# A change to a kernel

A Trainium2 kernel in Tile. Each change is traced through the code before it is run; then its result is given, and at the end why.

## The inputs

From the reference program:

~~~python
D_MODEL = 1024
BATCH = 1
SEQ = 256
DEPTH = 4
N_MIXERS = 4
N_HEADS = 8
HEAD_DIM = D_MODEL // N_HEADS
D_FF = 4 * D_MODEL
ROPE_THETA = 10000.0
NORM_EPS = 1e-6
NEG_INF = -1e30
NSA_KV_GROUPS = 2
NSA_HEADS_PER_GROUP = N_HEADS // NSA_KV_GROUPS
NSA_CMP_BLOCK = 32
NSA_CMP_STRIDE = 16
NSA_SEL_BLOCK = 64
NSA_SEL_TOPK = 16
NSA_WINDOW = 512
NSA_QBLOCK = 64
NSA_FORCE_BONUS = 1000.0
NSA_IN_DIM = N_HEADS * HEAD_DIM + 6 * NSA_KV_GROUPS * HEAD_DIM + 3 * N_HEADS
SB_QBLOCK = 128
CONV_WIDTH = 31
MOBA_BLOCK = 256
MOBA_TOPK = 3
MOBA_QBLOCK = 32
N_NSA = (DEPTH + 3) // 4
N_SB = (DEPTH + 2) // 4
N_CONV = (DEPTH + 1) // 4
N_MOBA = DEPTH // 4
kernel_name = 'hybrid_nsa_stickbreak_conformer_moba_trunk'
_drawn_inputs = setup_inputs
def setup_inputs(seed: int = 0) -> dict:
    key = jax.random.key(seed)
    keys = iter(jax.random.split(key, 32))
    def w(shape, fan_in):
        return jax.random.normal(next(keys), shape, jnp.float32) * (fan_in ** -0.5)
    def gain(shape):
        return 1.0 + 0.05 * jax.random.normal(next(keys), shape, jnp.float32)
    def small(shape, s):
        return s * jax.random.normal(next(keys), shape, jnp.float32)
    D, DH, L = D_MODEL, HEAD_DIM, NSA_CMP_BLOCK
    return {
        'x': jax.random.normal(next(keys), (BATCH, SEQ, D), jnp.float32),
        'attn_norm': gain((DEPTH, D)),
        'mlp_norm': gain((DEPTH, D)),
        'mlp_w_up': w((DEPTH, D, D_FF), D),
        'mlp_w_down': w((DEPTH, D_FF, D), D_FF),
        'nsa_w_in': w((N_NSA, D, NSA_IN_DIM), D),
        'nsa_q_norm': gain((N_NSA, DH)),
        'nsa_k_norm': gain((N_NSA, 3, DH)),
        'nsa_cmp_pos': small((N_NSA, 2, L, DH), 0.1),
        'nsa_w_cmp': w((N_NSA, 2, L, DH, DH), L * DH),
        'nsa_w_out': w((N_NSA, N_HEADS * DH, D), N_HEADS * DH),
        'sb_w_in': w((N_SB, D, 3 * N_HEADS * DH), D),
        'sb_w_out': w((N_SB, N_HEADS * DH, D), N_HEADS * DH),
        'conv_w_in': w((N_CONV, D, 2 * D), D),
        'conv_dw_w': w((N_CONV, CONV_WIDTH, D), CONV_WIDTH),
        'conv_dw_b': small((N_CONV, D), 0.02),
        'conv_ln_g': gain((N_CONV, D)),
        'conv_ln_b': small((N_CONV, D), 0.02),
        'conv_w_out': w((N_CONV, D, D), D),
        'moba_w_in': w((N_MOBA, D, 3 * N_HEADS * DH), D),
        'moba_q_norm': gain((N_MOBA, DH)),
        'moba_k_norm': gain((N_MOBA, DH)),
        'moba_w_out': w((N_MOBA, N_HEADS * DH, D), N_HEADS * DH),
    }
def setup_inputs(seed=0):
    import zlib
    import numpy as np
    out = dict(_drawn_inputs(seed))
    spreads = {}
    factors = {'nsa_q_norm': 3.948,
     'nsa_k_norm': 4.259,
     'conv_dw_b': 4.145,
     'conv_ln_g': 3.298,
     'conv_ln_b': 8.0,
     'moba_q_norm': 8.0,
     'moba_k_norm': 8.0}
    for name, (base, spread) in spreads.items():
        noise = np.random.default_rng([zlib.crc32(name.encode()), seed]).standard_normal(out[name].shape)
        drawn = base * np.exp(spread * noise) if base else spread * noise
        out[name] = __import__('jax').numpy.asarray(drawn.astype(out[name].dtype))
    for name, factor in factors.items():
        out[name] = (out[name] * factor).astype(out[name].dtype)
    return out
~~~

## The kernel

This version passes the check below. Parts that the changes do not touch are left out, as marked.

~~~python
import math
from contextlib import ExitStack
import numpy as np
import concourse.bass as bass
import concourse.tile as tile
from concourse import mybir
from concourse._compat import with_exitstack
F32 = mybir.dt.float32
F32R = mybir.dt.float32r
AF = mybir.ActivationFunctionType
ALU = mybir.AluOpType
AX = mybir.AxisListType
P = 128
S = 256
D = 1024
NT = S // P
KT = D // P
DFF = 4096
NH = 8
DH = 128
EPS = 1e-6
SCALE = DH ** -0.5
NEG = -1e30
CW = 31
NEG_SUM = -1e20
CU = 288
SUMS = ((0, 1, 2, 3), (4, 5), (6, 7))
CONV_PLAN = (
    (("stack", 0),),
# ... lines 30 to 43 stand in the diff
    [("kc", 0), ("kc", 1), ("vc", 0), ("vc", 1)],
    [("ks", 0), ("ks", 1), ("kw", 0), ("kw", 1)],
    [("q", 0), ("q", 1), ("q", 2), ("q", 3)],
    [("vs", 0), ("vw", 0), ("gates", 0)],
    [("vs", 1), ("vw", 1), ("q", 4)],
    [("q", 5), ("q", 6), ("q", 7)],
)
NSA_BASE = {"q": 0, "kc": 1024, "vc": 1280, "ks": 1536, "vs": 1792, "kw": 2048, "vw": 2304, "gates": 2560}
class Norm:
    pass
@with_exitstack
def trunk(ctx: ExitStack, tc: tile.TileContext, A: dict, out: bass.AP):
    nc = tc.nc
    const = ctx.enter_context(tc.tile_pool(name="const", bufs=1))
    rawp = ctx.enter_context(tc.tile_pool(name="rawp", bufs=3))
    hlp = ctx.enter_context(tc.tile_pool(name="hlp", bufs=8))
    act = ctx.enter_context(tc.tile_pool(name="act", bufs=2))
    sm = ctx.enter_context(tc.tile_pool(name="sm", bufs=4))
    ps = ctx.enter_context(tc.tile_pool(name="ps", bufs=2, space=bass.MemoryType.PSUM))
    def bank(tag, name):
        return ps.tile([P, 512], F32, tag=tag, bufs=4 if tag == "B" else 2, name=name)
    def start_norm(i):
        n = Norm()
        n.g = gains[:, i]
# ... lines 68 to 70 left out
    def split(hi, lo, src):
        a = nc.scalar.copy(hi, src)
        return a, nc.vector.tensor_sub(lo, src, hi.bitcast(F32))
    def prep(n, m):
# ... lines 75 to 77 left out
        nc.vector.scalar_tensor_tensor(lo, xr[:, m], n.g[:, m:m + 1], hi.bitcast(F32), op0=ALU.mult, op1=ALU.subtract)
# ... lines 79 to 84 left out
    def token_stats(n, tag):
        o = bank(tag, "ms")
# ... lines 87 to 92 left out
    def finish(m, o, n, scale=None):
        if scale is not None:
# ... lines 95 to 102 left out
        return [r[:, t:t + 1] for t in range(NT)]
    def broadcast_rows(dst, cols, tag):
        o = bank(tag, "bc")
        for t in range(NT):
            nc.tensor.matmul(o[:, t * P:(t + 1) * P], lhsT=cols[t].to_broadcast([P, P]), rhs=ident, start=t == 0,
                             stop=t == NT - 1, skip_group_check=True)
        if dst is None:
            return o
        nc.scalar.copy(dst, o[:, :S])
    def piece(src, n, parts, before=None):
        raw = rawp.tile([P, 2048], F32, tag="raw", name="raw")
        w = n // parts
        if before is None:
# ... lines 116 to 134 stand in the diff
                    views.append((wh[:, k * width:(k + 1) * width], wl[:, k * width:(k + 1) * width]))
        return views
    def mm3(o, aT, kt, t, w, first, last):
        wh, wl = w
# ... lines 139 to 147 stand in the diff
    def proj_T(aT, v, fs):
        os_ = [bank("B", "projT") for f in fs]
        for kt in range(KT):
            for o, f in zip(os_, fs):
                c = slice(f * P, (f + 1) * P)
                nc.tensor.matmul(o, lhsT=v[kt][0][:, c], rhs=aT[:, kt], start=kt == 0, stop=False)
                nc.tensor.matmul(o[:, :S], lhsT=v[kt][1][:, c], rhs=aT[:, kt, 0], start=False, stop=kt == KT - 1)
        return os_
    def mm3_T(o, w, aT, kt, first, last):
        wh, wl = w
        nc.tensor.matmul(o, lhsT=wh, rhs=aT[:, kt, 0], start=first, stop=False, skip_group_check=True)
        nc.tensor.matmul(o, lhsT=wh, rhs=aT[:, kt, 1], start=False, stop=False, skip_group_check=True)
        nc.tensor.matmul(o, lhsT=wl, rhs=aT[:, kt, 0], start=False, stop=last, skip_group_check=True)
    class Acc:
        def __init__(self):
            self.b = {}
        def add(self, m, w, aT, kt, first, last):
            if m // 2 not in self.b:
                self.b[m // 2] = bank("AC"[m // 4], f"acc{m // 2}")
            fs = slice(m * P, (m + 1) * P)
            mm3_T(self.tile(m), (w[0][:, fs], w[1][:, fs]), aT, kt, first and m % 2 == 0, last)
        def tile(self, m):
            return self.b[m // 2][:, (m % 2) * S:(m % 2 + 1) * S]
    class Out:
        def __init__(self, aT, w, n, early=4):
            self.aT, self.n = aT, n
            self.w, self.src = [], w
# ... lines 175 to 177 left out
        def load(self, parts):
            for i in parts:
                self.w += piece(self.src[:, i * 2048:(i + 1) * 2048], 2048, 2)
        def go(self, kts, ms):
            last = KT - 1 in kts
            pairs = [(m, kt) for m in ms for kt in kts] if last else [(m, kt) for kt in kts for m in ms]
            for m, kt in pairs:
                self.acc.add(m, self.w[kt], self.aT, kt, kt == 0, kt == KT - 1)
                if kt == KT - 1:
                    finish(m, self.acc.tile(m), self.n)
    def mlp(i, n, nxt_i, side=None):
        with tc.tile_pool(name=f"mlp{i}", bufs=2) as mp:
# ... lines 190 to 192 left out
            final = nxt_i is None
            nxt = None if final else start_norm(nxt_i)
            if final:
                rows = {}
                xs = [mp.tile([P, D], F32, tag=f"xs{t}", bufs=1, name=f"xs{t}") for t in range(NT)]
                rinv = sm.tile([P, NT], F32, tag="rinv", name="rinv")
            else:
                rinv = mp.tile([P, S], F32, tag="rinv", bufs=1, name="rinv")
            def stats():
                if final:
                    token_stats(n, "B")
                    nc.vector.reciprocal(rinv, n.me)
                    for t in range(NT):
                        for c in range(2):
                            pt = bank("B", "xt")
                            for k in range(4):
                                nc.tensor.transpose(pt[:, k * P:(k + 1) * P], xr[:, 4 * c + k, t * P:(t + 1) * P],
                                                    ident)
                            nc.scalar.copy(xs[t][:, c * 512:(c + 1) * 512], pt)
                else:
                    o = bank("B", "ms")
# ... lines 214 to 216 left out
            def up(j):
                v = col_chunk(A[f"up{i}"], j * 4096, 512)
                s = mp.tile([P, 4, S], F32, tag="s", name="s")
                os_ = []
                for f in range(4):
# ... lines 222 to 225 left out
                    nc.scalar.copy(b, o[:, S:])
                    nc.vector.tensor_add(s[:, f], o[:, :S], b)
                q = mp.tile([P, 4, S], F32, tag="q", name="q")
                nc.vector.scalar_tensor_tensor(q, s, 0.0, s, op0=ALU.max, op1=ALU.mult)
# ... lines 230 to 233 left out
            def down(j):
                w = []
                for h in range(2):
                    w += piece(A[f"down{i}"][:, (2 * j + h) * 2048:(2 * j + h + 1) * 2048], 2048, 2)
                u = uTs.pop(j)
                if final:
                    for h in range(2):
                        sl = slice(h * 512, (h + 1) * 512)
                        for t in range(NT):
                            if j == 0:
                                rows[t, h] = bank("AC"[h], f"dn{t}{h}")
# ... lines 245 to 247 left out
                            if j == 7:
                                nc.vector.scalar_tensor_tensor(xs[t][:, sl], rows[t, h], rinv[:, t:t + 1], xs[t][:, sl],
                                                               op0=ALU.mult, op1=ALU.add)
                                nc.sync.dma_start(out[t * P:(t + 1) * P, sl], xs[t][:, sl])
                    return
                pairs = [(m, k) for m in range(KT) for k in range(4)] if j == 7 else \
                    [(m, k) for k in range(4) for m in range(KT)]
                for m, k in pairs:
                    acc.add(m, w[k], u, k, j == 0 and k == 0, j == 7 and k == 3)
                    if j == 7 and k == 3:
                        finish(m, acc.tile(m), nxt, rinv)
            for j in range(9):
                if j < 8:
                    up(j)
                if j == 1:
                    stats()
                if j >= 1:
                    down(j - 1)
# ... lines 266 to 272 stand in the diff
            nc.sync.dma_start(g[:, i], bass.AP(tensor=a.tensor, offset=a.offset, ap=[[0, P], [DH, n], [1, DH]]))
        cs = st[:, 1024:].rearrange("p (t q i d) -> p t q i d", t=NT, q=2, i=2)
# ... lines 275 to 282 stand in the diff
    def head_scale(pool, v, nh, me, dst):
        sq = pool.tile([P, 4, DH], F32, tag="t2", bufs=3, name="sq")
        nc.scalar.activation(sq[:, :nh], v, AF.Square)
        ss = sm.tile([P, 4], F32, tag="ss", name="ss")
        nc.vector.tensor_reduce(ss[:, :nh], sq[:, :nh], axis=AX.X, op=ALU.add)
# ... lines 288 to 294 stand in the diff
            nc.vector.tensor_tensor(m1[:, :nh], v, g1, op=ALU.mult)
            nc.vector.tensor_tensor(m2[:, :nh].rearrange("p h (a b) -> p h a b", b=64), swapped(src, nh),
                                    g2.rearrange("p h (a b) -> p h a b", b=64), op=ALU.mult)
        else:
            for i in range(2):
                h2 = slice(2 * i, 2 * i + 2)
                nc.vector.tensor_tensor(m1[:, h2], v[:, h2], g1[i], op=ALU.mult)
                nc.vector.tensor_tensor(m2[:, h2].rearrange("p h (a b) -> p h a b", b=64),
                                        swapped(src[:, 2 * i * DH:], 2),
                                        g2[i].rearrange("p h (a b) -> p h a b", b=64), op=ALU.mult)
        nc.vector.tensor_add(m1[:, :nh], m1[:, :nh], m2[:, :nh])
        return m1
    def normed(pool, src, nh, me):
        rs = sm.tile([P, 4], F32, tag="rs4", name="rs4")
        v = src.rearrange("p (h d) -> p h d", d=DH)
        head_scale(pool, v, nh, me, rs[:, :nh])
        qn = pool.tile([P, 4 * DH], F32, tag="t2", bufs=3, name="qn")
        nc.vector.tensor_tensor(qn[:, :nh * DH].rearrange("p (h d) -> p h d", d=DH), v,
                                rs[:, :nh, None].to_broadcast([P, nh, DH]), op=ALU.mult)
        return qn[:, :nh * DH]
    def head_eps(n):
        got = []
        for t in range(NT):
            e = sm.tile([P, 1], F32, tag="heps", name="heps")
            nc.vector.tensor_scalar(e, n.me[:, t:t + 1], DH * EPS, None, op0=ALU.mult)
            got.append(e)
        return got
    def nsa(n, first):
        aT = n.xT
        nxt = start_norm(4)
        with tc.tile_pool(name="nsa", bufs=1) as sp:
            G = sp.tile([P, NT, 2, 4, DH], F32, name="G")
# ... lines 327 to 336 left out
            vcmp = sp.tile([32, DH], F32, name="vcmp")
            nc.vector.memset(kcat[:, :, 256:288], 0.0)
            nc.vector.memset(vcmp, 0.0)
            oT = act.tile([P, KT, 2, NT, P], F32R, tag="aT", name="oT")
            with tc.tile_pool(name="nsw", bufs=2) as wp:
                he, rx, nrx = [], [], []
                def stats():
                    token_stats(n, "B")
                    he.extend(head_eps(n))
                    rx.extend(rstd(n))
                    for t in range(NT):
                        r_ = sm.tile([P, 1], F32, tag="nrx", name="nrx")
# ... lines 349 to 359 stand in the diff
                    nc.vector.tensor_scalar(nrq[:, t, h0:h0 + nh], rq[:, t, h0:h0 + nh], -1.0, None, op0=ALU.mult)
                    r = rope(wp, src, nh, G[:, t, 0, 0:1].to_broadcast([P, nh, DH]),
# ... lines 362 to 376 stand in the diff
                        ts_ = slice(t * P, (t + 1) * P)
                        if not he:
                            stats()
                        if ci == 0:
                            kn = normed(wp, o[:, :256], 2, he[t])
                            r = rope(wp, kn, 2, G[:, t, 0, 1:2].to_broadcast([P, 2, DH]),
                                     G[:, t, 1, 1:2].to_broadcast([P, 2, DH]))
                            vc = wp.tile([P, 2, DH], F32, tag="vc", name="vc")
                            nc.scalar.mul(vc, o[:, 256:].rearrange("p (a b) -> p a b", b=P), rx[t])
                            transpose_to([(kcT[:, 0, :, ts_], (0, 2)), (kcT[:, 1, :, ts_], (2, 4))],
                                         [r[:, 0], r[:, 1], vc[:, 0], vc[:, 1]])
                        elif ci == 1:
                            kn = normed(wp, o, 4, he[t])
                            g1, g2 = ([G[:, t, i, 2 + k:3 + k].to_broadcast([P, 2, DH]) for k in range(2)]
                                      for i in range(2))
                            r = rope(wp, kn, 4, g1, g2, True)
# ... lines 393 to 395 left out
                        elif ci == 2:
                            queries(t, o, 0, 4)
                        elif ci == 5:
                            queries(t, o[:, :384], 5, 3)
                        else:
                            g = ci - 3
                            nc.scalar.mul(vv[:, t, :, g], o[:, :256].rearrange("p (a b) -> p a b", b=P), rx[t])
                            if ci == 3:
                                gt = wp.tile([P, 24], F32, tag="gt", name="gt")
                                nc.scalar.activation(gt, o[:, 256:280], AF.Exp, scale=nrx[t])
                                nc.vector.tensor_scalar(gt, gt, 1.0, None, op0=ALU.add)
                                nc.vector.reciprocal(gates[:, t].rearrange("p a b -> p (a b)"), gt)
                            else:
                                queries(t, o[:, 256:384], 4, 1)
# ... lines 410 to 415 stand in the diff
                        win = wp.tile([P, 960], F32, tag="win", bufs=1, name="win").rearrange(
                            "p (l g n) -> p l g n", g=2, n=15)
                        kc = kcT[:, kv]
                        for g in range(2):
                            src = bass.AP(tensor=kc.tensor, offset=kc.offset + g * S,
                                          ap=[kc.ap[0], [1, 32], [16, 15]])
                            nc.vector.tensor_tensor(win[:, :, g], src,
                                                    posT[:, kv, :, None].to_broadcast([P, 32, 15]), op=ALU.add)
                        pc = bank("B", "pc")
                        for hf in range(2):
                            raw = rawp.tile([P, 2048], F32, tag="raw", name="rawc")
                            nc.sync.dma_start(raw, A["nsa_cmp"][:, kv, hf * 2048:(hf + 1) * 2048])
                            for l in range(16):
                                ll = hf * 16 + l
# ... lines 430 to 435 stand in the diff
                            nc.tensor.transpose(pt[:, :30], kk[:30], ident[:30, :30])
                            for g in range(2):
                                nc.scalar.copy(kcat[:, g, 256:286], pt[:, :30])
                        else:
                            nc.scalar.copy(vcmp[:30], pc[:30, :DH])
                def scores(h, t):
                    g = h // 4
                    w = (1 + t) * P
                    q = qT[:, h, t * P:(t + 1) * P]
                    r_, nr = rq[:, t, h:h + 1], nrq[:, t, h:h + 1]
                    mx = sm.tile([P, 3], F32, tag="mx", name="mx")
                    if t == 0:
                        s0 = bank("B", "sc")
                        nc.tensor.matmul(s0[:, 256:288], lhsT=identr, rhs=mk[:, P + 32 * g:][:, :32],
                                         start=True, stop=False, skip_group_check=True)
                        nc.tensor.matmul(s0[:, :256], lhsT=identr, rhs=diag2, start=False, stop=False,
# ... lines 452 to 456 left out
                        views = [s0[:, :P], s0[:, P:256], s0[:, 256:288]]
                    else:
                        kb = kcat[:, g]
                        views = []
                        for br in range(2):
                            s0 = bank("B", f"sc{br}")
                            nc.tensor.matmul(s0[:, P:256], lhsT=identr, rhs=mk[:, :P], start=True, stop=False,
                                             skip_group_check=True)
                            if br == 0:
                                nc.tensor.matmul(s0[:, 256:288], lhsT=identr, rhs=mk[:, P + 64 + 32 * g:][:, :32],
# ... lines 467 to 475 left out
                            views.append(s0[:, :256])
                        views.append(cmp_view)
                    nc.vector.tensor_reduce(mx[:, 2:3], views[2], axis=AX.X, op=ALU.max)
                    nm = sm.tile([P, 3], F32, tag="nm", name="nm")
                    nc.vector.tensor_scalar(nm, mx, NEG_SUM, nr, op0=ALU.max, op1=ALU.mult)
                    pr = wp.tile([P, 544], F32, tag="pr", bufs=4, name="pr")
                    sums = sm.tile([P, 3], F32, tag="sums", name="sums")
                    for br, (a, b) in enumerate(((0, w), (w, 2 * w), (2 * w, 2 * w + 32))):
                        nc.scalar.activation(pr[:, a:b], views[br], AF.Exp, bias=nm[:, br:br + 1], scale=r_,
                                             accum_out=sums[:, br:br + 1])
                    co = sm.tile([P, 3], F32, tag="co", name="co")
                    nc.vector.tensor_scalar(co, sums, 1e-30, None, op0=ALU.max)
# ... lines 488 to 490 left out
                    nc.vector.tensor_tensor(v, v, co[:, 0:2, None].to_broadcast([P, 2, w]), op=ALU.mult)
                    nc.vector.tensor_scalar(pr[:, 2 * w:2 * w + 32], pr[:, 2 * w:2 * w + 32], co[:, 2:3], None,
                                            op0=ALU.mult)
                    return pr
                def mix(h, t, pr):
                    g = h // 4
                    nb = 1 + t
                    w = nb * P
                    pp = bank("C", "pp")
                    for i in range(2 * nb):
                        nc.tensor.transpose(pp[:, i * P:(i + 1) * P], pr[:, i * P:(i + 1) * P], ident)
                    PT = wp.tile([P, 4, P], F32, tag="PT", bufs=3, name="PT")
                    nc.scalar.copy(PT[:, :2 * nb], pp[:, :2 * w].rearrange("p (a b) -> p a b", b=P))
                    po = bank("C", "po")
                    nc.tensor.transpose(po[:32, :P], pr[:, 2 * w:2 * w + 32], ident)
                    PTc = wp.tile([32, P], F32, tag="PTc", bufs=3, name="PTc")
                    nc.scalar.copy(PTc, po[:32, :P])
                    ov = po[:, P:256]
                    for k in range(2 * nb):
# ... lines 510 to 524 stand in the diff
                tables()
                chunk(1)
                chunk(2)
                chunk(3)
                compress()
# ... lines 530 to 536 stand in the diff
                o.go(range(4), range(4, 8))
                o.go(range(4, 8), range(4, 8))
        return nxt
    def stick(n):
        aT = n.xT
        nxt = start_norm(5)
        with tc.tile_pool(name="sb", bufs=1) as sp, tc.tile_pool(name="sbw", bufs=2) as wp:
            mkr = sp.tile([P, 384], F32R, name="mkr")
            tri = sp.tile([P, 2, P], F32, name="tri")
            st = wp.tile([P, 384], F32, tag="e", bufs=3, name="st")
            nc.sync.dma_start(st, A["sb_mask"])
            nc.vector.tensor_copy(mkr, st)
            nc.sync.dma_start(tri, A["sb_tri"])
# ... lines 550 to 554 left out
            def stats():
                token_stats(n, "C")
                rx.extend(rstd(n))
                broadcast_rows(rbc, rx, "C")
            oT = act.tile([P, KT, 2, NT, P], F32R, tag="aT", name="oT")
            def heads_T(col, dst, h0, scale):
                v = col_chunk(A["sb_w"], col * 4096, 512)
                os_ = []
                for f in range(4):
# ... lines 564 to 569 left out
                    nc.scalar.copy(b, o[:, S:])
                    nc.vector.tensor_add(b, o[:, :S], b)
                    nc.vector.scalar_tensor_tensor(dst[:, h0 + f], b, scale, rbc, op0=ALU.mult, op1=ALU.mult)
            def values(col, hf):
                v = col_chunk(A["sb_w"], col * 4096, 512)
# ... lines 575 to 577 left out
            def weights(h):
                z = bank("B", "z")[:, :384]
                nc.tensor.matmul(z, lhsT=identr, rhs=mkr, start=True, stop=False, skip_group_check=True)
# ... lines 581 to 584 left out
                e = wp.tile([P, 384], F32, tag="e", bufs=3, name="e")
# ... lines 586 to 588 left out
                s_ = wp.tile([P, 384], F32, tag="sp", bufs=3, name="sp_")
                nc.vector.scalar_tensor_tensor(s_, z, 0.0, e, op0=ALU.max, op1=ALU.add)
                nc.tensor.matmul(z[:, :S], lhsT=tri[:, 0], rhs=s_[:, :S], start=False, stop=False,
                                 skip_group_check=True)
                nc.tensor.matmul(z[:, P:S], lhsT=tri[:, 1], rhs=s_[:, S:], start=False, stop=False,
                                 skip_group_check=True)
                nc.tensor.matmul(z[:, S:], lhsT=tri[:, 0], rhs=s_[:, S:], start=False, stop=True,
                                 skip_group_check=True)
                a = wp.tile([P, 384], F32, tag="a", bufs=4, name="a")
                nc.scalar.activation(a, z, AF.Exp)
                return a
            def mix(h, a):
                ov = bank("B", "ov")
# ... lines 602 to 612 left out
            o = Out(oT, A["sb_wo"], nxt)
            o.go(range(4), range(8))
            o.go(range(4, 8), range(8))
        return nxt
    def taps_tile(ch):
        w = tapp.tile([P, 4, 2, P], F32, tag=f"taps{ch}", name=f"taps{ch}")
        nc.vector.tensor_tensor(w.rearrange("p g m (c q) -> p (g m c) q", q=32),
                                eye[:, None, :].to_broadcast([P, 32, 32]),
                                tp[:, ch, :, None].to_broadcast([P, 32, 32]), op=ALU.mult)
        taps[ch] = w
    def conv(n):
        aT = n.xT
        nxt = start_norm(6)
        with tc.tile_pool(name="cv", bufs=1) as sp, tc.tile_pool(name="cvw", bufs=2) as wp, \
                tc.tile_pool(name="cvd", bufs=2, space=bass.MemoryType.DRAM) as dp:
            cw = sp.tile([P, KT, 3], F32, name="cw")
            nc.sync.dma_start(cw, A["conv_small"])
# ... lines 630 to 636 left out
            def stack(ch):
                dr = dp.tile([P, CU], F32, tag="dr", name="dr")
                nc.sync.dma_start(dr, up[:, ch])
# ... lines 640 to 643 left out
                ust[ch] = st
            def on_pe(ch):
                st = ust.pop(ch)
                for g in range(4):
                    o = bank("B", "cv")
                    for m in range(2):
                        nc.tensor.matmul(o[:, :S + 12], lhsT=taps[ch][:, g, m], rhs=st[:, g * CU + 16 * m:g * CU + 16 * m + S + 12],
                                         start=m == 0, stop=m == 1)
                    gs = slice(32 * g, 32 * g + 32)
                    nc.scalar.activation(ac[gs, ch], o[gs, 4 * g:4 * g + S], AF.Identity, bias=cw[gs, ch, 0:1])
                    for c in range(4):
                        if c != g:
                            nc.vector.tensor_tensor(ac[gs, ch], o[32 * c:32 * c + 32, 4 * c:4 * c + S], ac[gs, ch],
# ... lines 657 to 661 left out
            def sums(i):
                chs = SUMS[i]
                w = len(chs) * P
                pts = [bank("AC"[t], "uT") for t in range(NT)]
                for k, ch in enumerate(chs):
                    for t in range(NT):
                        nc.tensor.transpose(pts[t][:, k * P:(k + 1) * P], ac[:, ch, t * P:(t + 1) * P], ident)
# ... lines 669 to 675 left out
                if i == 0:
                    total(1)
                    nc.vector.tensor_scalar(nc_, su[:, :, 0], -1.0 / w, None, op0=ALU.mult)
                square(1)
                if i > 0:
                    total(1)
                square(0)
            outs = []
            def start_out(_):
                outs.append(Out(oT, A["conv_wo"], nxt, EARLY))
            def run(work):
                for kind, what in work:
                    {"stack": stack, "pe": on_pe, "sums": sums, "out": start_out}[kind](what)
            ahead = [col_chunk(A["conv_w"], 0, 512)]
            for c in range(4):
                v = ahead.pop(0)
# ... lines 692 to 697 stand in the diff
                        for kt in range(KT):
                            for m, (wi, xi) in enumerate(((0, 0), (0, 1), (1, 0))):
# ... lines 700 to 706 stand in the diff
                    ab = wp.tile([P, 2, S], F32, tag="ab", name="ab")
                    nc.vector.tensor_tensor(ab, o.rearrange("p (a b) -> p a b", a=2),
                                            rbc[:, None, :].to_broadcast([P, 2, S]), op=ALU.mult)
                    nc.scalar.activation(ab[:, 1], ab[:, 1], AF.Sigmoid)
                    nc.vector.tensor_mul(up[:, ch, CW - 1:CW - 1 + S], ab[:, 0], ab[:, 1])
                    run(CONV_PLAN[ch])
            mr = sm.tile([P, 2, NT], F32, tag="mr", name="mr")
            pre = sm.tile([P, 3, NT], F32, tag="lnp", name="lnp")
            ve = sm.tile([P, NT], F32, tag="ve", name="ve")
            d_ = sm.tile([P, NT], F32, tag="dm", name="dm")
            g = groups - 1
            for k, a in enumerate((su, s2)):
                nc.vector.tensor_reduce(pre[:, k], a[:, :, :g], axis=AX.X, op=ALU.add)
                nc.vector.tensor_scalar(pre[:, k], pre[:, k], 1.0 / D, None, op0=ALU.mult)
            nc.vector.tensor_add(pre[:, 2], pre[:, 0], nc_)
            nc.vector.scalar_tensor_tensor(d_, su[:, :, g], 1.0 / D, pre[:, 2], op0=ALU.mult, op1=ALU.add)
            nc.vector.scalar_tensor_tensor(mr[:, 0], su[:, :, g], 1.0 / D, pre[:, 0], op0=ALU.mult, op1=ALU.add)
            nc.vector.scalar_tensor_tensor(d_, d_, -1.0, d_, op0=ALU.mult, op1=ALU.mult)
            nc.vector.tensor_add(d_, d_, pre[:, 1])
            nc.vector.scalar_tensor_tensor(ve, s2[:, :, g], 1.0 / D, d_, op0=ALU.mult, op1=ALU.add)
            nc.vector.tensor_scalar(ve, ve, 0.0, EPS, op0=ALU.max, op1=ALU.add)
            nc.gpsimd.tensor_tensor(mr[:, 1], ve, nhalf[:, :NT], op=ALU.pow)
            rb = [broadcast_rows(None, [mr[:, i, t:t + 1] for t in range(NT)], "B") for i in range(2)]
            o = outs[0]
            for c0, w in STEPS:
                h = slice(c0, c0 + w)
                for k, op in enumerate((ALU.subtract, ALU.mult)):
                    nc.vector.tensor_tensor(ac[:, h], ac[:, h], rb[k][:, None, :S].to_broadcast([P, w, S]), op=op)
                for ch in range(c0, c0 + w):
                    nc.scalar.activation(ac[:, ch], ac[:, ch], AF.Silu, scale=cw[:, ch, 1:2], bias=cw[:, ch, 2:3])
# ... lines 737 to 740 left out
            o.go(range(4), range(8))
            o.go(range(4, 8), range(8))
        return nxt
    def moba(n):
        aT = n.xT
        nxt = start_norm(7)
        with tc.tile_pool(name="mb", bufs=1) as sp:
            G = sp.tile([P, NT, 2, 2, DH], F32, name="G")
            qT = sp.tile([P, NH, S], F32, name="qT")
            kT = sp.tile([P, NH, S], F32, name="kT")
            vv = sp.tile([P, NT, D], F32, name="vv")
            mkr = sp.tile([P, P], F32R, name="mkr")
            rq = sp.tile([P, NT, NH], F32, name="rq")
            oT = act.tile([P, KT, 2, NT, P], F32R, tag="aT", name="oT")
            with tc.tile_pool(name="mbw", bufs=2) as wp:
                st = wp.tile([P, 384], F32, tag="p2", bufs=4, name="st")
                he, rx = [], []
                def stats():
                    token_stats(n, "B")
                    he.extend(head_eps(n))
                    rx.extend(rstd(n))
# ... lines 762 to 768 stand in the diff
                    for t in range(NT):
                        o = os_[t]
                        if not he:
                            stats()
                        if ty == 1:
                            src = normed(wp, o, 4, he[t])
                        else:
                            src = o
# ... lines 777 to 786 stand in the diff
                    for t in range(NT):
                        nc.scalar.mul(vv[:, t, hf * 512:(hf + 1) * 512], os_[t], rx[t])
                def weights(h):
                    sc = bank("B", "sc")
                    nc.tensor.matmul(sc[:, P:384], lhsT=identr, rhs=mkr[:, None, :].to_broadcast([P, 2, P]), start=True,
                                     stop=False, skip_group_check=True)
                    nc.tensor.matmul(sc[:, :S], lhsT=qT[:, h, P:], rhs=kT[:, h], start=False, stop=False,
                                     skip_group_check=True)
                    nc.tensor.matmul(sc[:, S:384], lhsT=qT[:, h, :P], rhs=kT[:, h, :P], start=False, stop=True,
                                     skip_group_check=True)
                    nm = sm.tile([P, 2], F32, tag="nm", name="nm")
                    parts = ((1, slice(0, S)), (0, slice(S, 384)))
                    for t, sl in parts:
                        nc.vector.tensor_reduce(nm[:, t:t + 1], sc[:, sl], axis=AX.X, op=ALU.max)
                    nc.vector.scalar_tensor_tensor(nm, nm, -1.0, rq[:, :, h], op0=ALU.mult, op1=ALU.mult)
                    p = wp.tile([P, 384], F32, tag="p2", bufs=4, name="p")
                    sums = sm.tile([P, 2], F32, tag="sums", name="sums")
                    for t, sl in parts:
                        nc.scalar.activation(p[:, sl], sc[:, sl], AF.Exp, bias=nm[:, t:t + 1], scale=rq[:, t, h:h + 1],
                                             accum_out=sums[:, t:t + 1])
                    nc.vector.reciprocal(sums, sums)
                    for t, sl in parts:
                        nc.vector.tensor_scalar(p[:, sl], p[:, sl], sums[:, t:t + 1], None, op0=ALU.mult)
                    pp = bank("B", "pp")
                    for i, c in enumerate((S, 0, P)):
                        nc.tensor.transpose(pp[:, i * P:(i + 1) * P], p[:, c:c + P], ident)
                    pT = wp.tile([P, 384], F32, tag="pT", bufs=4, name="pT")
                    nc.scalar.copy(pT, pp[:, :384])
                    return pT
                def mix(h, pT):
                    ov = bank("B", "ov")
                    hs = slice(h * DH, (h + 1) * DH)
                    nc.tensor.matmul(ov[:, :S], lhsT=vv[:, 0, hs], rhs=pT[:, :S], start=True, stop=False)
                    nc.tensor.matmul(ov[:, P:S], lhsT=vv[:, 1, hs], rhs=pT[:, S:], start=False, stop=True)
                    split(oT[:, h, 0], oT[:, h, 1], ov[:, :S].rearrange("p (t c) -> p t c", c=P))
# ... lines 822 to 827 stand in the diff
                        mix(4 * hf + h, pT[h])
                o = Out(oT, A["moba_wo"], nxt)
                o.go(range(4), range(8))
                o.go(range(4, 8), range(8))
        return nxt
    xr = const.tile([P, KT, S], F32, name="xr")
    gains = const.tile([P, 8, KT], F32, name="gains")
    ident = const.tile([P, P], F32, name="ident")
    nc.scalar.dma_start(gains, A["norms"])
    nc.scalar.dma_start(ident, A["ident"])
    nhalf = const.tile([P, 4], F32, name="nhalf")
    nc.vector.memset(nhalf, -0.5)
# ... lines 840 to 842 left out
    feats = list(range(0, KT, 2))
    def load_x():
        m = feats.pop(0)
        nc.sync.dma_start(xr[:, m:m + 2], A["x"][:, m:m + 2])
        for i in range(2):
            prep(n, m + i)
    identr = const.tile([P, P], F32R, name="identr")
# ... lines 850 to 853 left out
    with tc.tile_pool(name="taps", bufs=1) as tapp:
        tp = tapp.tile([P, KT, 32], F32, name="tp")
        nc.sync.dma_start(tp, A["conv_taps"])
        eye = tapp.tile([P, 32], F32, name="eye")
        nc.sync.dma_start(eye, A["eye32"])
# ... lines 859 to 863 left out
def _chunks(w, cols):
    out = []
    for c in cols:
        a = np.concatenate([w[:, i:j] for i, j in c], axis=1)
        out.append(a.reshape(KT, P, -1).transpose(1, 0, 2).reshape(P, -1))
    return np.ascontiguousarray(np.concatenate(out, axis=1))
def _even(n, width=512):
    return [[(i, i + width)] for i in range(0, n, width)]
def _constants():
    half = DH // 2
    inv = (np.float32(10000.0) ** (-np.arange(half, dtype=np.float32) / np.float32(half))).astype(np.float32)
# ... lines 875 to 877 left out
    tab = np.stack([np.concatenate([c, c], 1) * r, np.concatenate([-s, s], 1) * r], 1)
    tab = np.stack([tab * SCALE, tab], 1)
    rope = np.ascontiguousarray(tab.reshape(NT, P, 2, 2, DH).transpose(1, 0, 2, 3, 4)).astype(np.float32)
# ... lines 881 to 885 left out
    for t in range(NT):
        for g in range(2):
# ... lines 888 to 890 left out
            mask.append(m)
# ... lines 892 to 894 left out
    tri = np.stack([np.where(i[:, None] >= i[None, :], -1.0, 0.0), np.full((P, P), -1.0)], 1).astype(np.float32)
    return {
        "ident": np.eye(P, dtype=np.float32), "rope": rope, "causal": causal,
        "nsa_mask": np.ascontiguousarray(mask.astype(np.float32)), "sb_mask": sbm, "sb_tri": np.ascontiguousarray(tri),
    }
def _layout(x):
# ... lines 901 to 910 left out
    for heads in NSA_CHUNKS:
        cols.append([(NSA_BASE[n] + i * DH, NSA_BASE[n] + (24 if n == "gates" else (i + 1) * DH)) for n, i in heads])
    w = f["nsa_w_in"][0]
    gates = [2560 + (b * NH + h) for h in range(NH) for b in (1, 2, 0)]
    a["nsa_w"] = _chunks(np.concatenate([w[:, :2560], w[:, gates]], axis=1), cols)
# ... lines 916 to 918 left out
    a["nsa_gain"], a["nsa_gsw"] = g, swap(g)
    g = np.concatenate([f["moba_q_norm"], f["moba_k_norm"]], axis=0)
    a["moba_gain"], a["moba_gsw"] = g, swap(g)
# ... lines 922 to 954 left out
~~~

## The check

Each version is built for the chip and then run in the instruction-level simulator with its race detector on. The run must end, and the outputs must be finite and agree with the reference within bounds. A version can fail by a data race, a semaphore race, a deadlock, NaN or inf, wrong values, a read of memory that it has not written, or a refusal by the build. The simulator fills memory that was never written with NaN and refuses most reads of bytes that still belong to an earlier tile. Tile gives a tile its slot at its first write; tiles of one tag take their slots in the order in which the code first writes them, while other ready work may be reordered; a deadlock over slots is found when the kernel is built.

## Change 1, to the kernel above

~~~diff
--- before.py
+++ after.py
@@ -30,14 +30,17 @@
     (("stack", 1),),
     (("stack", 2),),
     (("stack", 3),),
-    (("stack", 4), ("pe", 0)),
-    (("stack", 5), ("pe", 1)),
-    (("stack", 6), ("pe", 2), ("pe", 3)),
-    (("stack", 7), ("sums", 0), ("pe", 4), ("pe", 5), ("sums", 1), ("pe", 6), ("pe", 7), ("out", 0), ("sums", 2)),
+    (("stack", 4), ("pe", 0), ("pe", 1)),
+    (("stack", 5), ("pe", 2)),
+    (("stack", 6), ("pe", 3), ("pe", 4), ("sums", 0)),
+    (("stack", 7), ("pe", 5), ("sums", 1), ("pe", 6), ("pe", 7), ("out", 0), ("sums", 2)),
 )
 EARLY = 1
 LATE = 8
 STEPS = ((0, 1), (1, 1), (2, 2), (4, 2), (6, 2))
+TURNS = (6,)
+UNITS = ((4, 0), (4, 1)) + tuple((h, t) for t in range(2) for h in range(5, 8))
+M1 = 3
 LAG = 1
 UPF = 2
 NSA_CHUNKS = (
@@ -116,19 +119,19 @@
             nc.sync.dma_start(raw[:, :n], src)
         got = []
         for i in range(parts):
-            if before is not None:
-                before()
-                nc.sync.dma_start(raw[:, i * w:(i + 1) * w], src[:, i * w:(i + 1) * w])
             wh = hlp.tile([P, 1024], F32R, tag="wh", name="wh")
             wl = hlp.tile([P, 1024], F32R, tag="wl", name="wl")
             r = raw[:, i * w:(i + 1) * w]
+            if before is not None:
+                before()
+                nc.sync.dma_start(r, src[:, i * w:(i + 1) * w])
             nc.scalar.copy(wh[:, :w], r)
             nc.vector.tensor_sub(wl[:, :w], r, wh[:, :w].bitcast(F32))
             got.append((wh, wl))
         return got
-    def col_chunk(w, off, width, before=None):
+    def col_chunk(w, off, width, before=None, halves=(0, 1)):
         views = []
-        for half in range(2):
+        for half in halves:
             n = 4 * width
             for wh, wl in piece(w[:, off + half * n:off + (half + 1) * n], n, 2, before):
                 for k in range(2):
@@ -139,9 +142,15 @@
         nc.tensor.matmul(o, lhsT=aT[:, kt, 0, t, :], rhs=wh, start=first, stop=False)
         nc.tensor.matmul(o, lhsT=aT[:, kt, 0, t, :], rhs=wl, start=False, stop=False)
         nc.tensor.matmul(o, lhsT=aT[:, kt, 1, t, :], rhs=wh, start=False, stop=last)
+    waiting = []
+    def flush():
+        while waiting:
+            waiting.pop(0)()
     def proj(aT, views, width, tags):
         os_ = [bank(tag, "proj") for tag in tags]
         for kt in range(KT):
+            if kt in TURNS and waiting:
+                waiting.pop(0)()
             for t in range(NT):
                 mm3(os_[t][:, :width], aT, kt, t, views[kt], kt == 0, kt == KT - 1)
         return os_
@@ -266,7 +275,7 @@
                     if side is not None:
                         side(j - 1)
             return nxt
-    def gain_tables(G, tabs, gains, gsw, n):
+    def gain_tables(eng, G, tabs, gains, gsw, n):
         st = rawp.tile([P, 2048], F32, tag="raw", name="tabs")
         g = st[:, :2 * n * DH].rearrange("p (i n d) -> p i n d", i=2, n=n)
         for i, a in enumerate((gains, gsw)):
@@ -275,8 +284,8 @@
         nc.sync.dma_start(cs, tabs)
         for t in range(NT):
             for i in range(2):
-                nc.gpsimd.tensor_tensor(G[:, t, i, 0], g[:, i, 0], cs[:, t, 0, i], op=ALU.mult)
-                nc.gpsimd.tensor_tensor(G[:, t, i, 1:], g[:, i, 1:],
+                eng.tensor_tensor(G[:, t, i, 0], g[:, i, 0], cs[:, t, 0, i], op=ALU.mult)
+                eng.tensor_tensor(G[:, t, i, 1:], g[:, i, 1:],
                                         cs[:, t, 1, i][:, None, :].to_broadcast([P, n - 1, DH]), op=ALU.mult)
     def swapped(a, nh):
         return bass.AP(tensor=a.tensor, offset=a.offset + 64, ap=[a.ap[0], [DH, nh], [-64, 2], [1, 64]])
@@ -288,7 +297,7 @@
         nc.vector.tensor_scalar(ss[:, :nh], ss[:, :nh], me, None, op0=ALU.add)
         nc.gpsimd.tensor_tensor(dst, ss[:, :nh], nhalf[:, :nh], op=ALU.pow)
     def rope(pool, src, nh, g1, g2, shape4=None):
-        m1 = pool.tile([P, 4, DH], F32, tag="m1", name="m1")
+        m1 = pool.tile([P, 4, DH], F32, tag="m1", bufs=M1, name="m1")
         m2 = pool.tile([P, 4, DH], F32, tag="t2", bufs=3, name="m2")
         v = src.rearrange("p (h d) -> p h d", d=DH)
         if shape4 is None:
@@ -349,11 +358,13 @@
                         nc.vector.tensor_scalar(r_, rx[t], -1.0, None, op0=ALU.mult)
                         nrx.append(r_)
                 def transpose_to(dsts, srcs):
-                    pt = bank("B", "pt")
-                    for i, s_ in enumerate(srcs):
-                        nc.tensor.transpose(pt[:, i * P:(i + 1) * P], s_, ident)
-                    for d_, (a, b) in dsts:
-                        nc.scalar.copy(d_, pt[:, a * P:b * P].rearrange("p (a b) -> p a b", b=P))
+                    def go():
+                        pt = bank("B", "pt")
+                        for i, s_ in enumerate(srcs):
+                            nc.tensor.transpose(pt[:, i * P:(i + 1) * P], s_, ident)
+                        for d_, (a, b) in dsts:
+                            nc.scalar.copy(d_, pt[:, a * P:b * P].rearrange("p (a b) -> p a b", b=P))
+                    waiting.append(go)
                 def queries(t, src, h0, nh):
                     v = src.rearrange("p (h d) -> p h d", d=DH)
                     head_scale(wp, v, nh, he[t], rq[:, t, h0:h0 + nh])
@@ -362,15 +373,20 @@
                              G[:, t, 1, 0:1].to_broadcast([P, nh, DH]))
                     transpose_to([(qT[:, h0:h0 + nh, t * P:(t + 1) * P], (0, nh))], [r[:, h] for h in range(nh)])
                 kcT = wp.tile([P, 2, 2, S], F32, tag="kcT", bufs=1, name="kcT")
+                ahead = []
                 offs = [0]
                 for heads in NSA_CHUNKS:
                     offs.append(offs[-1] + 8 * sum(24 if m == "gates" else DH for m, _ in heads))
                 def chunk(ci):
                     width = (offs[ci + 1] - offs[ci]) // 8
-                    views = col_chunk(A["nsa_w"], offs[ci], width, first if ci == 0 else None)
                     if ci == 0:
-                        gain_tables(G, A["rope"], A["nsa_gain"], A["nsa_gsw"], 4)
-                        nc.vector.tensor_copy(identr, ident)
+                        views = col_chunk(A["nsa_w"], 0, width, first)
+                        ahead.extend(col_chunk(A["nsa_w"], offs[1], width, None, (0,)))
+                        gain_tables(nc.vector, G, A["rope"], A["nsa_gain"], A["nsa_gsw"], 4)
+                    elif ci == 1:
+                        views = ahead + col_chunk(A["nsa_w"], offs[1], width, None, (1,))
+                    else:
+                        views = col_chunk(A["nsa_w"], offs[ci], width)
                     os_ = proj(aT, views, width, "AC")
                     for t in range(NT):
                         o = os_[t]
@@ -410,6 +426,7 @@
                 def tables():
                     nc.sync.dma_start(mks, A["nsa_mask"])
                     nc.vector.tensor_copy(mk, mks)
+                    nc.gpsimd.tensor_copy(identr, ident)
                     nc.sync.dma_start(posT, A["nsa_pos"])
                 def compress():
                     for kv in range(2):
@@ -430,6 +447,7 @@
                                 nc.tensor.matmul(pc[:30, :DH], lhsT=win[:, ll].rearrange("p a b -> p (a b)"),
                                                  rhs=raw[:, l * DH:(l + 1) * DH], start=ll == 0, stop=ll == 31)
                         if kv == 0:
+                            flush()
                             kk = wp.tile([32, DH], F32, tag="kk", bufs=1, name="kk")
                             nc.scalar.copy(kk[:30], pc[:30, :DH])
                             pt = bank("B", "pt")
@@ -510,15 +528,14 @@
                         nc.tensor.matmul(ov, lhsT=vv[:, k % nb, k // nb, g], rhs=PT[:, k], start=k == 0, stop=False)
                     nc.tensor.matmul(ov, lhsT=vcmp, rhs=PTc, start=False, stop=True)
                     split(oT[:, h, 0, t], oT[:, h, 1, t], ov)
-                def attend(units, between=()):
-                    between = list(between)
+                def attend(units, first=None):
                     held = []
                     for i, (h, t) in enumerate(units):
+                        if first and i in first:
+                            first[i]()
                         held.append((h, t, scores(h, t)))
                         if i >= LAG:
                             mix(*held.pop(0))
-                        if between and i % 2:
-                            between.pop(0)()
                     for u in held:
                         mix(*u)
                 chunk(0)
@@ -530,7 +547,7 @@
                 attend([(h, t) for t in range(NT) for h in range(4)])
                 chunk(4)
                 chunk(5)
-                attend([(h, t) for t in range(NT) for h in range(4, 8)])
+                attend(UNITS, {1: lambda: waiting.pop(0)(), 2: flush})
                 o = Out(oT, A["nsa_wo"], nxt)
                 o.go(range(4), range(4))
                 o.go(range(4, 8), range(4))
@@ -692,6 +709,7 @@
                 if c < 3:
                     ahead.append(col_chunk(A["conv_w"], (c + 1) * 4096, 512))
                 for f in range(2):
+                    ch = 2 * c + f
                     o = bank("B", "ab")
                     for i in range(2):
                         fs = slice((2 * i + f) * P, (2 * i + f + 1) * P)
@@ -700,7 +718,6 @@
                                 nc.tensor.matmul(o[:, i * S:(i + 1) * S], lhsT=v[kt][wi][:, fs], rhs=aT[:, kt, xi],
                                                  start=kt == 0 and m == 0 and i == 0, stop=kt == KT - 1 and m == 2,
                                                  skip_group_check=True)
-                    ch = 2 * c + f
                     if ch == 0:
                         token_stats(n, "C")
                         broadcast_rows(rbc, rstd(n), "C")
@@ -762,7 +779,7 @@
                 def heads(col, dst, h0, ty):
                     v = col_chunk(A["moba_w"], col * 4096, 512)
                     if col == 0:
-                        gain_tables(G, A["rope"], A["moba_gain"], A["moba_gsw"], 2)
+                        gain_tables(nc.vector, G, A["rope"], A["moba_gain"], A["moba_gsw"], 2)
                         nc.sync.dma_start(st[:, :P], A["causal"])
                         nc.vector.tensor_copy(mkr, st[:, :P])
                     os_ = proj(aT, v, 512, "AC")
@@ -777,10 +794,12 @@
                             head_scale(wp, o.rearrange("p (h d) -> p h d", d=DH), 4, he[t], rq[:, t, h0:h0 + 4])
                         r = rope(wp, src, 4, G[:, t, 0, ty:ty + 1].to_broadcast([P, 4, DH]),
                                  G[:, t, 1, ty:ty + 1].to_broadcast([P, 4, DH]))
-                        pt = bank("B", "pt")
-                        for h in range(4):
-                            nc.tensor.transpose(pt[:, h * P:(h + 1) * P], r[:, h], ident)
-                        nc.scalar.copy(dst[:, h0:h0 + 4, t * P:(t + 1) * P], pt.rearrange("p (a b) -> p a b", b=P))
+                        def go(r=r, t=t):
+                            pt = bank("B", "pt")
+                            for h in range(4):
+                                nc.tensor.transpose(pt[:, h * P:(h + 1) * P], r[:, h], ident)
+                            nc.scalar.copy(dst[:, h0:h0 + 4, t * P:(t + 1) * P], pt.rearrange("p (a b) -> p a b", b=P))
+                        waiting.append(go)
                 def values(col, hf):
                     v = col_chunk(A["moba_w"], col * 4096, 512)
                     os_ = proj(aT, v, 512, "AC")
@@ -822,6 +841,7 @@
                 for hf in range(2):
                     heads(3 * hf, kT, 4 * hf, 1)
                     heads(3 * hf + 1, qT, 4 * hf, 0)
+                    flush()
                     pT = [weights(4 * hf + h) for h in range(4)]
                     values(3 * hf + 2, hf)
                     for h in range(4):
~~~

### Trace

1. Hunks in order.
- `CONV_PLAN`: `pe`/`sums` earlier; new `TURNS`, `UNITS`, `M1 = 3`.
- `piece`: `wh`/`wl` `tile()` calls move above `before()`; tags `wh`, `wl`, `raw`.
- `col_chunk`: `halves` argument.
- `waiting`, `flush`; `proj` pops one closure at `kt == 6`.
- `gain_tables`: takes `eng`, now VectorE; writes `G`.
- `rope`: tag `m1` gets 3 slots.
- `transpose_to`: deferred; bank `B`, `kcT`, `qT`, tags `m1`, `vc`.
- `chunk`: prefetch of half 0 of chunk 1; `identr` copy removed.
- `tables`: `nc.gpsimd.tensor_copy(identr, ident)`, F32 to F32R.
- `compress`: `flush()` after the `kv == 0` matmuls.
- `attend`: `first` hooks; second call uses `UNITS`.
- `conv`: `ch` computed earlier.
- `moba`: VectorE tables, deferred transposes, `flush()` before `weights`.

2. `piece`. Slots are given at first write. The order stays `before()`, DMA into `r`, copy to `wh`, subtract to `wl`. `r` is the same slice as before. `ch = 2 * c + f` has the same value in its new place. Both close.

3. Prefetch. `hlp` has 8 slots per tag; each half makes 2 `wh` and 2 `wl`. Chunk 0 holds 4, the prefetch 2 more, 6 before `proj` reads any. Chunk 1 adds half 1: 8 at most. `offs[1] = 8*512`, `half * n` with `n = 2048`; `ahead` gives kt 0..3 and the second call kt 4..7. `raw` (3 slots): two pieces, the prefetch, then `tabs` waits for the first raw tile, released by its copy and subtract, which come earlier in code. No cycle.

4. The `waiting` queue in `nsa`. Name closures by chunk and t; m1 tiles numbered in write order.
- chunk(0): `proj` finds it empty. Pushes 0a (m1 #1, vc), 0b (#2, vc).
- chunk(1): `proj` pops 0a. Line 393 to 395 are left out; `kcat` columns for selected and window keys are written there, by the shape of the other branches through `transpose_to`. t=0: m1 #3, slot 3. t=1: m1 #4 needs a fourth slot while #2, #3 are held by 0b and 1a; #1 was read by 0a, so its slot frees. Queue: 0b, 1a, 1b; live m1: #2, #3, #4.
- chunk(2): `proj` pops 0b, freeing #2. t=0: `queries` writes #5 into that slot. Live: #3, #4, #5. t=1: `queries` needs #6. Queue at that moment: 1a, 1b, 2a.

5. Can #6 get a slot? The readers of #3 are the transposes of 1a, which the code emits at `kt == 6` of chunk(3)'s `proj`. Tile gives slots during scheduling and may reorder ready work, so code position alone does not block. The question is what 1a needs: #3 (written), `ident`, and a bank of tag `B` (4 slots), in the order of first writes of that tag. Between 0b's `pt` and 1a's `pt` nothing else writes a `B` tile: `stats` ran in chunk 0, `proj` uses `A` and `C`. So 1a is ready, frees #3, and #6 proceeds. `vc` (2 slots) holds two tiles only. If lines 393 to 395 transpose directly, the queue is only shorter.

6. chunk(3): `proj` pops 1a; `ci == 3` pushes nothing. Queue: 1b, 2a, 2b. Its matmuls need `os_` slots of `A` and `C` (2 each), chunk 1's released after `normed`. Chunk 2's `o` at t=1 is read by `rope` into #6, covered by step 5.

7. `compress` reads `kcT[:, kv]` for both t through `src`. Writers 0a and 0b were emitted in chunks 1 and 2, before the read. At `kv == 0`, `pc` takes a `B` slot, then `flush()` emits 1b, 2a, 2b. `pc` stays held until `kk[:30]` is copied, and the copy depends only on `pc`. The three `pt` tiles cycle through the other 3 slots. `pc`'s matmuls need `win`, which needs `kcT`, not m1 #6. The queue is empty before the first `attend`, so `qT` heads 0..3 and `kcat` are written before `scores`.

8. chunk(4): empty pop; `queries(t, ..., 4, 1)` pushes 4a, 4b (#7, #8). chunk(5): pops 4a; pushes 5a, 5b (#9, #10). #10 needs one of three slots: #7 freed by 4a, live #8, #9, #10. Queue: 4b, 5a, 5b.

9. `attend(UNITS, ...)`: units (4,0), (4,1), (5,0), (6,0), (7,0), (5,1), (6,1), (7,1). i=0 reads `qT[:, 4, 0:128]`, written by 4a. i=1 pops 4b first, then reads `qT[:, 4, 128:256]`. i=2 flushes 5a, 5b before heads 5..7. `rq`, `nrq` are written in `queries` directly. All eight (h, t) for heads 4..7 occur once, so `oT` is complete. The removed `between` was empty in the printed call; lines around the first call pass no second argument.

10. `identr`. First printed reader is in `scores`, after `tables()`, which follows `chunk(0)`. Lines 850 to 853 are left out. Is GpSimd legal here? Both operands are SBUF; the Trainium skill, "GPSIMD Engine Reference", lists `tensor_copy` and bars only PSUM. On a float32r output from GpSimd the Trainium skill does not say. Values are 0 and 1, unchanged by rounding. This stays open as a build risk. Its GpSimd neighbours are the `pow` ops on other tiles, ordered by Tile.

11. `gain_tables` on VectorE: both inputs are views of `st`, starting at partition 0, so the same quadrant. Broadcast `[P, n-1, DH]` is a free-dim step of 0. `G` is written before `rope` in both mixers.

12. `moba`. `heads(0)` pushes a, b (#1, #2); `heads(1)` pops a, writes #3, then #4 into #1's slot. `flush()` emits three closures before `weights` reads `kT`, `qT`. `go` binds `r`, `t` by default; `dst`, `h0` belong to each `heads` call. `hf = 1` repeats from an empty queue, and nothing leaks out of `nsa`.

13. `CONV_PLAN`, run after `up[:, ch]` is written. ch4: pe0, pe1; ch5: pe2; ch6: pe3, pe4, sums0; ch7: pe5, sums1, pe6, pe7, out, sums2. Each `ust.pop` follows its `stack`. `SUMS[0]` needs `ac` 0..3, done by ch6; `SUMS[1]` needs 4, 5; `SUMS[2]` 6, 7. In code order, the entries in `ust` peak at 5 at `stack 4` (0..4), the same peak as the old plan, then 4. `sums(0)` holds one `A` and one `C` bank before ch7's `ab` in `B`; `token_stats` on `C` finished at ch0. Lines 669 to 675 are left out, so its use of other tags cannot be traced.

14. Space. `m1` grows by one slot, 4*128*4 = 2048 bytes per partition, in `nsw` and `mbw`. The total cannot be formed from the printed lines.

15. Weighing. No moved read precedes its writer: `kcT`, `qT`, `kcat`, `kT` are all closed by pops and flushes. The riskiest new access is m1 #6 in chunk(2), a fourth tile on three slots whose release lies later in code; it is closed by `waiting.pop(0)()` in the next `proj`, whose `B` bank has no earlier unwritten tile. A slot deadlock there is the first remaining risk, then a refusal over the GpSimd float32r copy or 2 KiB more SBUF. None is shown certain, so the forecast is a pass.

Verdict before the run: it passes the check (chance of passing: 66 in 100).

### Result

The version passed the check.

## Why change 1 passed

A near version read memory that it had not written, or went out of bounds:

~~~text
RuntimeError: Attempt to read data for sbuf tensor qT_95 (id: 20) accessed memory that's uninitialized
~~~

From that version to this one:

~~~diff
--- before.py
+++ after.py
@@ -548,5 +548,5 @@
                 chunk(4)
                 chunk(5)
-                attend(UNITS, {2: flush})
+                attend(UNITS, {1: lambda: waiting.pop(0)(), 2: flush})
                 o = Out(oT, A["nsa_wo"], nxt)
                 o.go(range(4), range(4))
~~~

The tightest place is the deferred transposes into `qT` before the second `attend`. A `transpose_to` only queues a closure, so `qT` is written when that closure is emitted. After chunk(4) the queue holds the two head-4 closures. The pop at `kt == 6` in chunk(5)'s `proj` emits the t=0 one, and chunk(5) adds two more. Three remain: head 4 at t=1, then heads 5..7 at t=0 and t=1.

`UNITS` starts `(4, 0), (4, 1)`. Unit 0 reads `qT[:, h, t * P:(t + 1) * P]` at columns 0..127, already written. Unit 1 reads columns 128..255 of head 4. The hook `1: lambda: waiting.pop(0)()` runs before `scores(h, t)` and emits exactly that writer. `2: flush` then covers heads 5..7.

The near version has only `{2: flush}`. Unit 1's matmul is traced before its writer, so Tile has no write to order it after. The message names `qT_95` as uninitialized. It does not name the columns; the hook that differs only moves the writer of head 4, t=1 ahead of unit 1, so that slice is the read.

The rule comes from the code: every queued writer must be emitted before the first reader of its bytes. On a chip that read would likely take stale SBUF bytes (not run).

The trace in hindsight. Step 9 decided it: "i=1 pops 4b first, then reads `qT[:, 4, 128:256]`", with the queue count of step 8.

The result settles the open doubts for the check: the GpSimd copy into float32r `identr` builds, the extra 2048 bytes of `m1` fit, and the three `m1` slots give no slot deadlock in chunk(2). The GpSimd float32r write on a chip is not run.

Steps 4 and 5 rested on left-out lines for the `ci == 1` transposes, step 9 on the left-out matmuls of `scores` that read `q`, step 10 on left-out lines near `identr`, and step 13 on left-out lines of `stack` and `sums`.

To carry over. When a change defers writes into a queue of closures, run the pushes and pops by hand and check, for each reader in code order, that the closure writing its exact slice has been emitted. Check the first units after the last push most closely, since a flush placed one unit late leaves a read with no writer.
